# A change to a kernel

A Trainium2 kernel in raw Bass. Each change is traced through the code before it is run; then its result is given, and at the end why.

## The inputs

From the reference program:

~~~python
D_MODEL = 1024
BATCH = 1
SEQ = 1024
DEPTH = 2
DEC_BATCH = 8
DEC_SEQ = 4
PAST_LEN = 1024
PAGE_SIZE = 128
HEAD_DIM = 128
N_MEM = 256
ML_HEADS = 4
ML_W = ML_HEADS * HEAD_DIM
ML_CHUNK = 128
GM_GROUPS = 4
GM_GW = 128
GM_W = GM_GROUPS * GM_GW
GM_CHUNK = 128
AT_HEADS = 8
AT_KV_HEADS = 2
AT_W = AT_HEADS * HEAD_DIM
KV_W = AT_KV_HEADS * HEAD_DIM
IDX_HEADS = 8
IDX_DIM = 64
TOPK_MAX = 256
Q_BLOCK = 128
XA_HEADS = 4
XA_W = XA_HEADS * HEAD_DIM
ROPE_THETA = 500000.0
ROPE_FRAC = 4
NORM_EPS = 1e-6
N_EVEN = (DEPTH + 1) // 2
N_ODD = DEPTH // 2
EVEN_SPLITS = (ML_W, ML_W, ML_W, ML_W, ML_HEADS, ML_HEADS, ML_W,
               GM_W, GM_W, GM_W,
               XA_W, XA_W)
ODD_SPLITS = (AT_W, KV_W, KV_W, AT_W,
              IDX_HEADS * IDX_DIM, IDX_HEADS, IDX_DIM,
              XA_W, XA_W)
EVEN_IN = sum(EVEN_SPLITS)
ODD_IN = sum(ODD_SPLITS)
EVEN_OUT = ML_W + GM_W + XA_W
ODD_OUT = AT_W + XA_W
kernel_name = 'hybrid_mlstm_gmlp_dsa_decoder_step'
~~~

The reference program's inputs, by name, type and shape:

~~~text
x_prompt: float32 [1, 1024, 1024]
x_sample: float32 [8, 4, 1024]
state_mlstm_C: float32 [1, 8, 4, 128, 128]
state_mlstm_n: float32 [1, 8, 4, 128]
state_mlstm_m: float32 [1, 8, 4]
cache_attn_k: float32 [1, 80, 128, 2, 128]
cache_attn_v: float32 [1, 80, 128, 2, 128]
cache_idx_k: float32 [1, 80, 128, 64]
cache_mem_k: float32 [2, 8, 256, 4, 128]
cache_mem_v: float32 [2, 8, 256, 4, 128]
page_table: int32 [8, 8]
mem_prompt: float32 [1, 256, 1024]
norm_even: float32 [1, 1024]
w_in_even: float32 [1, 1024, 5128]
b_if_even: float32 [1, 8]
mlstm_hnorm: float32 [1, 512]
gmlp_ln_g: float32 [1, 512]
gmlp_ln_b: float32 [1, 512]
gmlp_w: float32 [1, 4, 128, 128]
gmlp_b: float32 [1, 4, 128]
w_out_even: float32 [1, 1536, 1024]
norm_odd: float32 [1, 1024]
w_in_odd: float32 [1, 1024, 4168]
attn_qn: float32 [1, 128]
attn_kn: float32 [1, 128]
w_out_odd: float32 [1, 1536, 1024]
w_mem_kv: float32 [2, 1024, 1024]
mem_qn: float32 [2, 128]
mem_kn: float32 [2, 128]
~~~

## The kernel

This version passes the check below. Parts that the changes do not touch are left out, as marked.

~~~python
import concourse.bass as bass
from concourse import mybir
from contextlib import ExitStack
import numpy as np
F32 = mybir.dt.float32
F32R = mybir.dt.float32r
ALU = mybir.AluOpType
ACT = mybir.ActivationFunctionType
AX = mybir.AxisListType
P = 128
D = 1024
KC = D // P
# ... lines 13 to 21 left out
QH, KVH = 8, 2
# ... lines 23 to 146 left out
    at = 3584 + CW * (q - EARLY_SLICES[0])
# ... lines 148 to 150 left out
    at = 2 * k - 2 if k else NEXT_SLOT
# ... lines 152 to 155 left out
def out_project(nc, c, a):
# ... lines 157 to 160 left out
    with Stage(nc, "out0") as s:
# ... lines 162 to 290 left out
        def _(act):
# ... lines 292 to 319 left out
            for t in range(2):
                if t:
                    act.wait_ge(sqd, 1)
                A(junk, x(t), ACT.Square, accum_out=c.ssq[:, t:t + 1]).then_inc(sqd, 1)
# ... lines 324 to 330 left out
        def _(dve):
# ... lines 332 to 347 left out
            def scale(t):
# ... lines 349 to 366 left out
            for t in range(2, TILES):
                lower(t + 1)
                sums(t)
                if t in (3, 4):
                    scale(t - 3)
# ... lines 372 to 377 left out
def index_memory(c, L):
    c.bias = L.sb("bias", [P, bias_at(TILES)])
# ... lines 380 to 438 left out
def layer0_front(nc, c, a, o):
# ... lines 440 to 444 left out
    RING, RAW, ST, WM = RING_EVEN, 4, 3, 4
    UNITS = len(ORDER) * T1
# ... lines 447 to 451 left out
    with Stage(nc, "layer0") as s:
# ... lines 453 to 459 left out
        S, X = s.sb("scratch", [P, 7232]), c.scratch
# ... lines 461 to 484 left out
        mss, mx, tot = ([s.sb(f"{n}{u}", [P, NH]) for u in range(2)] for n in ("mem_rstd", "mem_max", "mem_total"))
# ... lines 486 to 490 left out
        bias = s.sb("bias", [P, 1])
        before, fade = s.sb("m_before", [NH, 16]), s.sb("fade", [NH, 16])
# ... lines 493 to 540 left out
        squ, red, rs, qt, qe, sc, nm, ex, pt, pa, pd, od, yd, rcp = (s.sem(n) for n in (
            "mem_squares", "mem_sums", "mem_rstd_made", "mem_q_transposed", "mem_qT_copied", "mem_scores", "mem_neg_max",
            "mem_exps", "mem_p_transposed", "mem_pT_by_act", "mem_pT_by_dve", "mem_mixed", "mem_y", "mem_reciprocals"))
        cc_in, masked, sc2, pn, pm, vmix = [s.sem("cached_in", 2)] + [s.sem(n) for n in (
            "masked", "cached_scores", "p_normed", "p_masked", "values_mixed")]
# ... lines 546 to 602 left out
        def _(sp):
# ... lines 604 to 651 left out
            def loads_rows():
                sp.dma_start(bias[0:NH, :], a["b_if_even"][0, 0:NH].unsqueeze(1)).then_inc(par_in, 16)
                sp.dma_start(bias[32:32 + NH, :], a["b_if_even"][0, NH:2 * NH].unsqueeze(1)).then_inc(par_in, 16)
# ... lines 655 to 1075 left out
        def _(pe):
# ... lines 1077 to 1153 left out
            def turn():
                pe.wait_ge(rows_d, 1)
                pe.wait_ge(ex, TILES)
# ... lines 1157 to 1175 left out
            def scores(t):
                pe.wait_ge(qe, t + 1)
                if t:
                    pe.wait_ge(ex, t)
# ... lines 1180 to 1185 left out
            def turned(t):
                pe.wait_ge(ex, t + 1)
# ... lines 1188 to 1193 left out
            def mix(t):
                pe.wait_ge(pa, t + 1)
                pe.wait_ge(pd, t + 1)
                if t:
                    pe.wait_ge(yd, t)
                for g in range(NH):
                    for i in range(MC):
                        ins = T.matmul(psA[:, 512 + P * g:512 + P * g + P], prT[:, MC * g + i, :],
                                       c.vals[0][:, i, P * g:P * g + P], start=(i == 0), stop=(i == MC - 1))
                ins.then_inc(od, 1)
            def mems():
# ... lines 1205 to 1208 left out
                for j in range(TILES):
# ... lines 1210 to 1215 left out
                    mix(j)
                    yield
            def cacheds():
                queries(TILES)
                yield
                for n in range(NB + 1):
                    if n:
                        pe.wait_ge(cc_in[(n - 1) % 2], 16 * ((n - 1) // 2 + 1))
                        if n == 1:
                            pe.wait_ge(masked, 1)
# ... lines 1226 to 1393 left out
        def _(act):
# ... lines 1395 to 1413 left out
            def square(j):
# ... lines 1415 to 1420 left out
                A(junk[0:rows, :], x[u][0:rows, :], ACT.Square, accum_out=ssq[0:rows, u:u + 1]).then_inc(sqd, 1)
# ... lines 1422 to 1446 left out
            def keys():
                yield
                yield
                for p in range(16):
# ... lines 1451 to 1453 left out
                    if p % 8 == 7:
                        act.wait_ge(kkt, l + 1)
                        act.wait_ge(kg_in, 48)
                        for i in range(MC):
                            A(c.keysT[l][:, :, P * i:P * i + P], heads(psC[:, 512 * i:512 * i + 512]), ACT.Copy, scale=qn2[:, l:l + 1])\
# ... lines 1459 to 1467 left out
            def rows():
                act.wait_ge(lse, 1)
                A(f, f, ACT.Exp, scale=-1.0).then_inc(lsd, 1)
                act.wait_ge(lsd, 1)
                A(f, f, ACT.Ln, bias=1.0).then_inc(lsd, 1)
# ... lines 1473 to 1477 left out
                A(R[32:32 + NH, :], R[32:32 + NH, :], ACT.Exp).then_inc(rexp, 1)
                A(R[64:64 + NH, :], m, ACT.Exp, scale=-1.0).then_inc(rexp, 1)
                A(R[96:96 + NH, :], R[96:96 + NH, :], ACT.Exp).then_inc(rexp, 1)
                A(fade[:, :], fade[:, :], ACT.Exp).then_inc(rexp, 1)
# ... lines 1482 to 1487 left out
            def front(t):
# ... lines 1489 to 1493 left out
                else:
                    A(qTs, heads(psA[:, 0:NH * SMP]), ACT.Copy, scale=qn2[:, 0:1]).then_inc(qe, 1)
            def exps(t):
# ... lines 1497 to 1500 left out
                if t == TILES:
                    A(pr[:, 0:MEM], psB[:, 0:MEM], ACT.Exp, bias=rows_mx[:, :], scale=rows_rstd[:, :], accum_out=rows_tot[:, :]).then_inc(ex, 1)
                    return
                for g in range(NH):
                    ins = A(pr[0:rows, MEM * g:MEM * g + MEM], psB[:, MEM * g:MEM * g + MEM], ACT.Exp,
                            bias=mx[u][0:rows, g:g + 1], scale=mss[u][0:rows, g:g + 1], accum_out=tot[u][0:rows, g:g + 1])
                ins.then_inc(ex, 1)
# ... lines 1508 to 1533 left out
            def state():
# ... lines 1535 to 1538 left out
                A(sZ, sZ, ACT.Exp).then_inc(zex, 1)
# ... lines 1540 to 1554 left out
            def inter_of(i):
                act.wait_ge(lmm, i + 1)
                act.wait_ge(hd_, i)
                for h in range(NH):
                    ins = A(num[:, h, :], psC[:, pair(psC, h)], ACT.Copy, scale=col(TILE[i], W_, h))
                ins.then_inc(ind, 1)
            def exps_of(i):
                act.wait_ge(zz, i + 1)
                A(Z, Z, ACT.Exp).then_inc(zex, 1)
# ... lines 1564 to 1590 left out
        def _(dve):
# ... lines 1592 to 1632 left out
            def norms():
                def scale(j):
# ... lines 1635 to 1651 left out
                scale(0)
# ... lines 1653 to 1656 left out
                scale(1)
# ... lines 1658 to 1661 left out
                scale(2)
                yield
                for j in range(2, T1):
# ... lines 1665 to 1671 left out
                    if j + 1 < T1:
                        scale(j + 1)
# ... lines 1674 to 1703 left out
            def rows():
# ... lines 1705 to 1709 left out
                link(V.tensor_scalar(lf, gates[32:32 + NH, :], bias[32:32 + NH, 0:1], None, ALU.add))
                V.scalar_tensor_tensor(f, lf, -1.0, lf, ALU.mult, ALU.max).then_inc(lse, 1)
                link(V.tensor_scalar(li, li, bias[0:NH, 0:1], None, ALU.add))
# ... lines 1713 to 1753 left out
            def sums(t):
                u, rows = t % 2, rows_in(t)
                dve.wait_ge(squ, t + 1)
                if t >= 2:
                    dve.wait_ge(ex, t - 1)
                V.tensor_reduce(mss[u][0:rows, :], heads(sq[0:rows, :]), AX.X, ALU.add).then_inc(red, 1)
            def maxima(t):
                u, rows = t % 2, rows_in(t)
                dve.wait_ge(sc, t + 1)
                if t >= 2:
                    dve.wait_ge(ex, t - 1)
# ... lines 1765 to 1768 left out
                link(V.tensor_reduce(mx[u][:, :], heads(psB[:, :]), AX.X, ALU.max))
                dve.wait_ge(rs, t + 1)
                V.scalar_tensor_tensor(mx[u][0:rows, :], mx[u][0:rows, :], -1.0, mss[u][0:rows, :], ALU.mult, ALU.mult).then_inc(nm, 1)
# ... lines 1772 to 1776 left out
            def outs_of(t):
                u = t % 2
                dve.wait_ge(ex, t + 1)
                V.reciprocal(tot[u][:, :], tot[u][:, :]).then_inc(rcp, 1)
# ... lines 1781 to 1783 left out
                for g in range(NH):
                    e = slice(P * g, P * g + P)
                    ins = V.scalar_tensor_tensor(gx[u][:, e], psA[:, 512 + P * g:512 + P * g + P], tot[u][:, g:g + 1],
# ... lines 1787 to 1814 left out
            def cacheds():
# ... lines 1816 to 1821 left out
                ins.then_inc(masked, 1)
# ... lines 1823 to 1828 left out
                dve.wait_ge(ex, T1)
                V.reciprocal(rows_tot[:, :], rows_tot[:, :]).then_inc(rcp, 1)
# ... lines 1831 to 1857 left out
            def h_of(i):
# ... lines 1859 to 1863 left out
                link(V.reciprocal(den[0:rows, :], den[0:rows, :]))
# ... lines 1865 to 2035 left out
def front_plan():
    UNITS = 8 * (TILES + 1)
# ... lines 2038 to 2067 left out
def layer1_front(nc, c, a, o):
    T1, B, FIRST, K, N = TILES + 1, TILES, TOPK // P, TOPK, PAST + NT
    ORDER = ((3, False), (4, False), (7, True), (0, False), (1, False), (2, False), (5, True), (6, True))
    WK, RING, RAW, ST, PAGED = IH + ID, 12, 4, 3, 4
    UNITS = len(ORDER) * T1
    BLOCKS = range(FIRST, B)
    BY_ACT, BY_DVE = (7, 6, 5, 4), (3, 2)
# ... lines 2075 to 2080 left out
    rows_at = lambda i: c.bias[:, bias_at(i):bias_at(i + 1)]
# ... lines 2082 to 2090 left out
    with Stage(nc, "front") as s:
# ... lines 2092 to 2097 left out
        S = c.scratch
# ... lines 2099 to 2109 left out
        kT = [c.bias[:, 1024 * u:1024 * u + 1024] for u in range(PAGED)]
# ... lines 2111 to 2139 left out
        mss, mx, tot = ([s.sb(f"{n}{u}", [P, NH]) for u in range(2)] for n in ("mem_rstd", "mem_max", "mem_total"))
# ... lines 2141 to 2159 left out
        cd, ca, cn, turned, edged, overs, nsd, bd = (s.sem(n) for n in (
            "candidates", "counts_by_act", "counts_by_dve", "rows_turned", "edges", "counts_over", "left_out", "bias"))
        q_in, g_in, ystored = s.sem("q_in", 2), s.sem("gate_in", 2), s.sem("y_stored", 2)
        squ, red, rs, qt, qe, sc, nm, ex, pt, pa, pd, od, yd, rcp, qn_in, pch2 = (s.sem(n) for n in (
# ... lines 2164 to 2166 left out
        cc_in, masked, sc2, pn, pm, vmix = [s.sem("cached_in", 2)] + [s.sem(n) for n in (
            "masked", "cached_scores", "p_normed", "p_masked", "values_mixed")]
# ... lines 2169 to 2362 left out
        def _(pool):
# ... lines 2364 to 2422 left out
            def blocks():
                pool.wait_ge(xs, 1)
                for i in range(FIRST):
                    if i:
                        G.memset(c.bias[:, bias_at(i):bias_at(i) + i * P], 0.0).then_inc(low, 1)
                    G.tensor_copy(c.bias[:, bias_at(i) + i * P:bias_at(i + 1)], c.neg_qk[:, :]).then_inc(low, 1)
# ... lines 2429 to 2502 left out
        def _(pe):
# ... lines 2504 to 2626 left out
            def scores(t):
                pe.wait_ge(qe, t + 1)
                if t:
                    pe.wait_ge(ex, t)
# ... lines 2631 to 2635 left out
            def turned(t):
                pe.wait_ge(ex, t + 1)
# ... lines 2638 to 2643 left out
            def mix(t):
                pe.wait_ge(pa, t + 1)
                pe.wait_ge(pd, t + 1)
                if t:
                    pe.wait_ge(yd, t)
                for g in range(NH):
                    for m in range(MC):
                        ins = T.matmul(psA[:, 512 + P * g:512 + P * g + P], prT[:, MC * g + m, :],
                                       c.vals[1][:, m, P * g:P * g + P], start=(m == 0), stop=(m == MC - 1))
                ins.then_inc(od, 1)
            def mems():
# ... lines 2655 to 2657 left out
                for k in range(TILES + 1):
# ... lines 2659 to 2663 left out
                    if k:
                        mix(k - 1)
# ... lines 2666 to 2668 left out
            def cacheds():
                queries(TILES)
                yield
                for b in range(NB + 1):
                    if b:
                        pe.wait_ge(cc_in[(b - 1) % 2], 16 * ((b - 1) // 2 + 1))
                        if b == 1:
                            pe.wait_ge(masked, 1)
                            pe.wait_ge(ex, TILES)
# ... lines 2678 to 2727 left out
        def _(act):
# ... lines 2729 to 2782 left out
            def square(t):
# ... lines 2784 to 2789 left out
                A(junk[0:rows, :], x[u][0:rows, :], ACT.Square, accum_out=ssq[0:rows, u:u + 1]).then_inc(sqd, 1)
# ... lines 2791 to 2801 left out
            def smps():
# ... lines 2803 to 2809 left out
                for j in range(2):
                    A(xr[j][:, 0:PAST], psX[j][:, :], ACT.Relu, scale=ID ** -0.5).then_inc(xsr, 1)
                for j in range(2):
                    A(tmp[:, j, :], psA[:, 512 * j:512 * j + SMP], ACT.Relu, scale=ID ** -0.5).then_inc(xsr, 1)
                yield
                yield
            def relus():
                for i, hs in PARTS:
                    for h in hs:
# ... lines 2819 to 2821 left out
                        A(xr[h % 2][:, 0:width(i)], psX[h % 2][:, 0:width(i)], ACT.Relu, scale=ID ** -0.5).then_inc(xr_d, 1)
                    yield
            def finds():
                for k in range(ROUNDS):
                    act.wait_ge(cd, k + 1)
                    for i in BY_ACT:
                        j = COL[i]
                        A(flags_at(i), rows_at(i), ACT.Sign, bias=cand[:, j:j + 1], scale=minus[:, j:j + 1] if k else -1.0,
                          accum_out=cnt[:, j:j + 1]).then_inc(ca, 1)
                    yield
                def in_order(i):
                    j = COL[i]
                    A(rows_at(i), rows_at(i), ACT.Copy, scale=sign[:, j:j + 1]).then_inc(turned, 1)
                def above(n, j, rows, x):
                    if n:
                        act.wait_ge(overs, n)
                    A(signs[0:rows, 0:x.shape[-1]], x, ACT.Sign, bias=edge[0:rows, j:j + 1], accum_out=over[0:rows, j:j + 1])\
# ... lines 2839 to 2851 left out
                def left_out(n, v):
                    act.wait_ge(nsd, n + 1)
                    A(v, v, ACT.Copy, scale=NEG).then_inc(bd, 1)
# ... lines 2855 to 2869 left out
            def front(t):
# ... lines 2871 to 2876 left out
                else:
                    A(qTs, heads(psA[:, 0:NH * SMP]), ACT.Copy, scale=qn[:, 0:1]).then_inc(qe, 1)
            def exps(t):
# ... lines 2880 to 2883 left out
                if t == TILES:
                    A(pr[:, 0:MEM], psB[:, 0:MEM], ACT.Exp, bias=rows_mx[:, :], scale=rows_rstd[:, :], accum_out=rows_tot[:, :]).then_inc(ex, 1)
                    return
                for g in range(NH):
                    ins = A(pr[0:rows, MEM * g:MEM * g + MEM], psB[:, MEM * g:MEM * g + MEM], ACT.Exp,
                            bias=mx[u][0:rows, g:g + 1], scale=mss[u][0:rows, g:g + 1], accum_out=tot[u][0:rows, g:g + 1])
                ins.then_inc(ex, 1)
# ... lines 2891 to 2922 left out
            def head_squares():
                def squared(y, ssq, hs, done, at=2048):
                    for j, h in enumerate(hs):
                        ins = A(S[:, at + HD * j:at + HD * j + HD], y[:, HD * h:HD * h + HD], ACT.Square, accum_out=ssq[:, h:h + 1])
                    ins.then_inc(done, 1)
                def scaled(y, ssq, hs):
                    for h in hs:
                        e = slice(HD * h, HD * h + HD)
                        ins = A(y[:, e], y[:, e], ACT.Copy, scale=ssq[:, h:h + 1])
                    return ins
                yield
                yield
                act.wait_ge(k_rows_in, 32)
                for n in range(4):
                    if n >= 2:
                        act.wait_ge(ksq, n - 1)
                    squared(KR, k_ssq, range(4 * n, 4 * n + 4), ksq, 2048 + 512 * (n % 2))
                    yield
                act.wait_ge(q_rows_in[0], 16)
                for n in range(2):
                    act.wait_ge(ksq, n + 3)
                    squared(c.q_rows[0], c.qk_ssq[0], range(4 * n, 4 * n + 4), hsq, 2048 + 512 * n)
                    yield
                act.wait_ge(krs, 1)
                for hs in (range(0, 5), range(5, 10), range(10, 16)):
                    scaled(KR, k_ssq, hs).then_inc(ksc, 1)
                    yield
                act.wait_ge(q_rows_in[1], 16)
                squared(c.q_rows[1], c.qk_ssq[1], range(4), hsq, 3072)
                yield
                act.wait_ge(hsq, 3)
                squared(c.q_rows[1], c.qk_ssq[1], range(4, QH), hsq, 3072)
                yield
                for u in range(2):
                    act.wait_ge(hrs, u + 1)
# ... lines 2958 to 2964 stand in the diff
                    yield
            heads_of_rows = head_squares()
            follow(plan, UNITS, dense, amid, norm=squares(), prep=copies(), smp=smps(), index=relus(), find=finds(), mem=mems(), cached=exps_of_cached(),
                   qk=heads_of_rows, qk_amid=heads_of_rows, copy=copies_of_mems(), cached_copy=cacheds(), decide=idle())
            act.wait_ge(bd, NOW)
        @block.vector
        def _(dve):
            V = nc.vector
            link = Link(dve, dch)
            def slice_w(q):
                chunk, r = q // KC, q % RING
                from_, there = slice_in(q)
                dve.wait_ge(*there)
                if q >= RING:
                    was, k = divmod(q - RING, KC)
                    if k < KC // 2:
                        dve.wait_ge(freed, KC // 2 * was + k + 1)
                    else:
                        dve.wait_ge(mm, T1 * (was + 1))
                if ORDER[chunk][1]:
                    link(V.tensor_scalar(wh[:, r, :], from_[:, :], 0.5, None, ALU.mult))
                    V.scalar_tensor_tensor(wl[:, r, :], from_[:, :], 0.5, wh[:, r, :], ALU.mult, ALU.subtract).then_inc(split_d, 1)
                else:
                    split(V, link, from_[:, :], wh[:, r, :], wl[:, r, :]).then_inc(split_d, 1)
            def finished(n):
                chunk, t = n // T1, tile_at(*divmod(n, T1))
                rows = rows_in(t)
                dve.wait_ge(tanhs, evacuated(n)[1])
                v = st_of(n)[0:rows, :]
# ... lines 2994 to 3030 left out
            def norms():
                def scale(t):
# ... lines 3033 to 3058 left out
                scale(2)
                yield
                for t in range(2, T1):
# ... lines 3062 to 3070 left out
                    if t + 1 < T1:
                        scale(t + 1)
# ... lines 3073 to 3105 left out
            def adds():
                for i, hs in PARTS:
# ... lines 3108 to 3117 left out
                    if hs[-1] == IH - 1:
                        own = c.bias[:, bias_at(i + 1) - P:bias_at(i + 1)]
# ... lines 3120 to 3139 left out
            def limits():
                for i in BLOCKS:
                    j = COL[i]
                    n = width(i)
                    nonneg, neg = (n - 2 * K + 1, 2 * K - 1 - n) if i in BY_ACT else (n - K, K - 1)
                    V.memset(limit[:, j:j + 1], float(nonneg))
                    V.memset(base_k[:, j:j + 1], float(neg))
                    V.memset(spread[:, j:j + 1], float(nonneg - neg))
# ... lines 3148 to 3170 left out
            def finds():
# ... lines 3172 to 3174 left out
                for k in range(ROUNDS):
                    for j, rows, v, to in mine:
                        ins = V.tensor_scalar(to, v, cand[0:rows, j:j + 1], 0.0, ALU.is_lt, ALU.add, accum_out=cnt[0:rows, j:j + 1])
# ... lines 3178 to 3197 left out
                for n, i in enumerate(BY_ACT):
# ... lines 3199 to 3201 left out
                    link(V.tensor_scalar(mask, v, pref[:, j:j + 1], 0.0, ALU.is_le, ALU.add, accum_out=cnt[:, j:j + 1]))
# ... lines 3203 to 3216 left out
                def tied(n):
# ... lines 3218 to 3223 left out
                    link(V.tensor_scalar(e, v, at, 0.0, ALU.is_equal, ALU.add, accum_out=ties[0:rows, j:j + 1]))
# ... lines 3225 to 3249 left out
            def sums(t):
                u, rows = t % 2, rows_in(t)
                dve.wait_ge(squ, t + 1)
                if t >= 2:
                    dve.wait_ge(ex, t - 1)
                V.tensor_reduce(mss[u][0:rows, :], heads(sq[0:rows, :]), AX.X, ALU.add).then_inc(red, 1)
            def maxima(t):
                u, rows = t % 2, rows_in(t)
                dve.wait_ge(sc, t + 1)
                if t >= 2:
                    dve.wait_ge(ex, t - 1)
# ... lines 3261 to 3264 left out
                link(V.tensor_reduce(mx[u][:, :], heads(psB[:, :]), AX.X, ALU.max))
                dve.wait_ge(rs, t + 1)
                V.scalar_tensor_tensor(mx[u][0:rows, :], mx[u][0:rows, :], -1.0, mss[u][0:rows, :], ALU.mult, ALU.mult).then_inc(nm, 1)
# ... lines 3268 to 3272 left out
            def outs(t):
                u = t % 2
                dve.wait_ge(ex, t + 1)
                V.reciprocal(tot[u][:, :], tot[u][:, :]).then_inc(rcp, 1)
# ... lines 3277 to 3279 left out
                for g in range(NH):
                    v = slice(P * g, P * g + P)
                    ins = V.scalar_tensor_tensor(gx[u][:, v], psA[:, 512 + P * g:512 + P * g + P], tot[u][:, g:g + 1],
# ... lines 3283 to 3310 left out
            def cacheds():
# ... lines 3312 to 3317 left out
                ins.then_inc(masked, 1)
# ... lines 3319 to 3324 left out
                dve.wait_ge(ex, T1)
                V.reciprocal(rows_tot[:, :], rows_tot[:, :]).then_inc(rcp, 1)
# ... lines 3327 to 3376 left out
def layer1_back(nc, c, a, o):
    T1, L, B = TILES + 1, TILES, TILES
    SC = HD ** -0.5
    QK, H10, N = (QH + KVH) * HD, QH + KVH, PAST + NT
    JOBS, UNITS, AHEAD, RAW = QH * B, 16, 3, 4
# ... lines 3382 to 3389 left out
    block_of = lambda g: ROW_TILES[nth(g)]
    last_job = [max(g for g in range(JOBS) if nth(g) == n) for n in range(B)]
    first_job = [min(g for g in range(JOBS) if nth(g) == n) for n in range(B)]
    width = lambda g: (block_of(g) + 1) * P
    halves = lambda g: [(k, min(512, width(g) - k)) for k in range(0, width(g), 512)]
    first_half = [sum(len(halves(j)) for j in range(g)) for g in range(JOBS + 1)]
    START = [0, 1, 8, 16, 24, 32, 40]
    TURN = [7, 8, 9, 9, 9, 9, 9]
    STEPS = [[(p, s - START[p]) for p in range(PREPS) if 0 <= s - START[p] < TURN[p] + 3] for s in range(57)]
    TURNED = lambda p: 2 * p + 1 if p else 2
    SPLITS = [[w, w + 1] for w in range(0, 8, 2)] + [[w] for w in range(8, 2 * OUT_CHUNKS)]
    unit = lambda u: (u // 8, u // 4 % 2, u % 4)
    seq_of = lambda u: 4 * (u // 8) + u % 4
    plan = back_plan()
    with Stage(nc, "back") as s:
        with Stage(nc, "back_first") as first:
            G = first.sb("smp", [P, 2 * OUT_CHUNKS * D])
            F = first.sb("scratch", [P, 6304])
        wh, wl = (s.sb(n, [P, OUT_CHUNKS, D], F32R) for n in ("w_hi", "w_lo"))
        yt = [s.sb(f"yT{u}", [P, 3072], F32R) for u in range(2)]
        s.sb("scratch_end", [P, 160])
        X = c.scratch
        s.sb("kT", [P, KVH * SEQ])
        kT, qT1 = c.kT, s.sb("qT1", [P, 1024])
        v, gc2 = s.sb("v", [P, T1, KVH * HD]), s.sb("gate2", [P, QH * HD])
        kTs = F[:, 6144:6208].rearrange("p (n t) -> p n t", n=KVH)
        own = F[:, 6240:6256].rearrange("p (r b) -> p r b", r=2)
        rt = c.rope
        sm, pT, qT = ([F[:, 1024 * u:1024 * u + 1024] for u in us] for us in ((0, 1, 2), (3, 4), (5,)))
        qT += [qT1[:, :], G[:, 11264:12288]]
        gc = [c.keysT[1][:, :, :].rearrange("p h m -> p (h m)"), c.vals[1][:, :, :].rearrange("p m n -> p (m n)"), gc2[:, :]]
        pT = [t.rearrange("p (k q) -> p k q", q=P) for t in pT]
        qT = [t.rearrange("p (h q) -> p h q", q=P) for t in qT]
        mx, neg, tot, rec = ([F[:, at + w * u:at + w * u + w] for u in range(r)] for at, w, r in (
            (6256, 2, 3), (6262, 1, 3), (6265, 1, 4), (6269, 1, 2)))
        minus = F[:, 6271:6272]
        gam, tmp = c.qk_gam, c.qk_tmp
        rows_ssq = F[:, 6208:6238].rearrange("p (u h) -> p u h", u=3)
        at_rows = lambda p: c.qk_smp if p == 1 else c.q_rows[(p + 1) % 2 if p else 0]
        heads_in = lambda p: H10 if p == 1 else QH
        rows_of = lambda p: at_rows(p)[0:rows_in(PREP[p]), 0:HD * heads_in(p)]
        ssq_of = lambda p: rows_ssq[0:rows_in(PREP[p]), p % 3, 0:heads_in(p)]
        WH, WL = G[:, 0:OUT_CHUNKS * D], G[:, OUT_CHUNKS * D:2 * OUT_CHUNKS * D]
        place = lambda u: u if u < 10 else u - 8
        wide = {r: (WH[:, 2048 + 1024 * (r - 2):2048 + 1024 * (r - 1)] if r < 4 else WL[:, 1024 * r:1024 * r + 1024] if r < 8
                    else WH[:, 4096:5120] if r == 8 else WH[:, 5120:6144]).rearrange("p (n k) -> p n k", n=KVH) for r in range(2, 10)}
        keys_of = lambda u, n: c.raw[KVH * u + n] if u < 2 else wide[place(u)][:, n, :]
        qz = WH[:, 6144:8192].rearrange("p (n b q) -> p n b q", n=KVH, b=NB)
        xr = WH[:, 8192:8192 + 2 * N].rearrange("p (r k) -> p r k", r=2)
        pn = WH[:, 10304:10368].rearrange("p (r k) -> p r k", r=2)
        pnT = WH[0:SMP, 10368:10624].rearrange("p (r q) -> p r q", r=2)
        vp = [of[:, at:at + 2048].rearrange("p (g n) -> p g n", g=PAGES) for of, at in (
            (WL, 0), (WL, 2048), (WH, 0), (WH, 2048), (WL, 4096), (WL, 6144), (WL, 0), (WL, 2048))]
        by_pool = lambda u: (2, 3) if u % 2 == 0 else (3,)
        spT = WL[:, 8192:10240].rearrange("p (r k q) -> p r k q", r=2, k=PAGES)
        gs = WL[0:4 * NT, 10240:12288].rearrange("p (n b d) -> p n b d", n=KVH, b=NB)
        eq, cum = WL[:, 8192:8960], WL[:, 8960:9728]
        ties, need = F[:, 6272:6273], F[:, 6273:6274]
        smx, sneg, stot = F[:, 6274:6280].rearrange("p (r n) -> p r n", r=2), F[:, 6280:6282], F[:, 6282:6284]
        dve_tmp = WL[:, 11520:12032].rearrange("p (j h d) -> p j h d", j=4, h=QH)
        sq_of = lambda p: (WL[:, 10240:11520] if p < 3 else X[:, 2048:3072])[0:rows_in(PREP[p]), 0:HD * heads_in(p)]
        raw = c.raw
        yb, x = ([X[:, at + w * u:at + w + w * u] for u in range(2)] for at, w in ((0, 1536), (3072, D)))
        yh, yl = ([t[:, at:at + 1536].rearrange("p (k q) -> p k q", q=P) for t in yt] for at in (0, 1536))
        psS, psX = s.ps("s", 1024), s.ps("x", 1024)
        psT, psO = c.banks[:, 0:1024], c.banks[:, 1024:2048]
        bankO, bankQ, bankX, bankY = psO[:, 0:512], psO[:, 512:1024], psX[:, 0:512], psX[:, 512:1024]
        kq_in, vp_in, w_in = s.pool_sem("kp_by_pool_in", 4), s.pool_sem("vp_by_pool_in", 3), s.pool_sem("w_in", RAW)
        qk_in, v_in, kst = s.sem("qk_in", 3), s.sem("v_in", 3), s.sem("k_stored")
# ... lines 3459 to 3465 left out
        ss, md, ng, ex, tr, te, od, rc, yd = (s.sem(n) for n in (
            "scores", "masked", "neg_max", "exps", "p_transposed", "pT_copied", "mixed", "reciprocal", "y"))
# ... lines 3468 to 3480 left out
        first_group = [sum(len(groups(j)) for j in range(g)) for g in range(JOBS + 1)]
# ... lines 3482 to 3506 left out
        def _(sp):
# ... lines 3508 to 3565 left out
                for u in range(UNITS + 6):
                    if u + AHEAD < UNITS:
                        load_k(u + AHEAD)
                    if 12 <= u < 14:
                        n = u - 12
                        sp.wait_ge(red, 3)
                        sp.wait_ge(rq2, 1)
                        for t in range(NT):
                            sp.dma_start(gs[4 * t:4 * t + 4, n], by_token(c.h_odd, O_GC, n, t)).then_inc(gs_in, 16)
                    if u == UNITS:
                        sp.wait_ge(sc2, 3)
                    if UNITS <= u < UNITS + 2:
                        load_v(3, range(4 * (u - UNITS), 4 * (u - UNITS) + 4))
                    if u == UNITS + 2:
                        sp.wait_ge(sc2, 4)
                    if UNITS + 2 <= u < UNITS + 4:
                        load_v(5, range(4 * (u - UNITS - 2), 4 * (u - UNITS - 2) + 4))
                    yield
                for w in range(2 * NB):
                    if w == 4:
                        sp.wait_ge(pvd, 1)
                        sp.wait_ge(vq_in[0], 16 * PAGES)
                        load_v(7, range(PAGES))
                    yield
            def jobs():
                for g in range(JOBS + 4):
                    for n in range(B):
                        if g == last_job[n] + (4 if n == B - 1 else 5):
                            store_y(n)
                        if g == last_job[n] + 7 and n + 3 < B:
# ... lines 3596 to 3608 stand in the diff
                    load_x(j)
                while True:
                    yield
            def load_y(j):
                t, u = TILE[j], j % 2
                if j == 0:
                    sp.wait_ge(sst, 16 * 2 * 4)
                    sp.wait_ge(qtr, TURNED(PREPS - 1))
                    sp.wait_ge(kst, 16)
                else:
                    sp.wait_ge(stored[(j - 1) % 3], 16 * ((j - 1) // 3 + 1))
                    if j >= 2:
                        sp.wait_ge(ytr, 3 * (j - 1))
                sp.dma_start(yb[u][0:rows_in(t), :], c.y_odd[cols_in(t), :]).then_inc(y_in[u], 16)
            def load_x(j):
                t, u = TILE[j], j % 2
                if j >= 2:
                    sp.wait_ge(fin[u], 16 * (j // 2))
                sp.dma_start(x[u][0:rows_in(t), :], x_rows(t)).then_inc(x_in[u], 16)
            def store_out(j):
                t, u = TILE[j], j % 2
                if j == T1 - 1:
                    for n, e in enumerate(HALVES):
                        sp.wait_ge(add, j + n + 1)
                        sp.dma_start(out_rows(t)[:, e], x[u][:, e]).then_inc(fin[u], 16)
                    return
                sp.wait_ge(add, j + 1)
                sp.dma_start(out_rows(t), x[u][0:rows_in(t), :]).then_inc(fin[u], 16)
            def outputs():
                yield
# ... lines 3639 to 3651 left out
        def _(pool):
            G = nc.gpsimd
            link = Link(pool, pch)
            def preps():
                G.memset(minus[:, :], -SC).then_inc(made, 1)
# ... lines 3657 to 3730 left out
        def _(pe):
# ... lines 3732 to 3823 left out
                for j, (k, w) in enumerate(halves(g)):
                    m = first_half[g] + j
                    if m >= 2:
                        pe.wait_ge(md, m - 1)
                    T.matmul(psS[:, 512 * (m % 2):512 * (m % 2) + w], qT[n % 3][:, h, :], kT[:, h // 4, k:k + w], start=True, stop=True)\
                        .then_inc(ss, 1)
            def transposes(g):
                pe.wait_ge(ex, g + 1)
                if g == 0:
                    pe.wait_ge(qcp, 4)
                for j, (k, n) in enumerate(groups(g)):
                    before = [e for e in range(g) if len(groups(e)) > j]
                    if before:
                        pe.wait_ge(te, first_group[before[-1]] + j + 1)
                    for q in range(n):
                        ins = T.transpose(psT[:, 512 * j + P * q:512 * j + P * q + P], sm[g % 3][:, P * (k + q):P * (k + q) + P], c.ident[:, :])
                    ins.then_inc(tr, 1)
            def mix(g):
                i, h = block_of(g), head(g)
                pe.wait_ge(te, first_group[g + 1])
                if g:
                    pe.wait_ge(yd, g)
                else:
                    pe.wait_ge(qcp, 4)
                pe.wait_ge(v_in[0], 16)
                if i >= 4:
                    pe.wait_ge(v_in[1], 16)
                for k in range(i + 1):
                    ins = T.matmul(bankO[:, 0:P], pT[g % 2][:, k, :], v[:, k, HD * (h // 4):HD * (h // 4) + HD], start=(k == 0), stop=(k == i))
# ... lines 3853 to 3864 stand in the diff
                t, u = TILE[j], j % 2
                rows = rows_in(t)
                pe.wait_ge(y_in[u], 16 * (j // 2 + 1))
                for m, bank in enumerate(Y_BANKS):
                    if j:
                        pe.wait_ge(ylo, 3 * (j - 1) + m + 1)
                    elif m == 0:
                        pe.wait_ge(te, first_group[JOBS])
                    for k in range(4):
                        at = P * (4 * m + k)
                        ins = T.transpose(bank[:, P * k:P * k + rows], yb[u][0:rows, at:at + P], c.ident[0:rows, 0:rows])
                    ins.then_inc(ytr, 1)
            def product(j):
                rows, u = rows_in(TILE[j]), j % 2
                acc = (psS, psO)[u]
                pe.wait_ge(ylo, 3 * j + 3)
                pe.wait_ge(wsd, 2 * OUT_CHUNKS)
                pe.wait_ge(whi, 2 * OUT_CHUNKS)
                if j == 1:
                    pe.wait_ge(yd, JOBS)
                    pe.wait_ge(qcp, 2 * B)
                elif j:
                    pe.wait_ge(add, j - 1)
                for k in range(0 if j == T1 - 1 else OUT_CHUNKS):
                    for e in HALVES:
                        if j == 0:
                            T.matmul(acc[0:2 * SMP, e], yh[0][:, k, 0:2 * SMP], wh[:, k, e], start=(k == 0), stop=False, skip_group_check=True)
                            ins = T.matmul(acc[0:2 * SMP, e], yh[0][:, k, 0:2 * SMP], wl[:, k, e], start=False, stop=(k == OUT_CHUNKS - 1),
                                           skip_group_check=True)
# ... lines 3894 to 3918 left out
        def _(act):
# ... lines 3920 to 3952 left out
                        if n >= 3:
                            act.wait_ge(ss, first_half[last_job[n - 3] + 1])
                        A(qT[n % 3][:, 4 * j:4 * j + 4, :], heads(bankQ), ACT.Copy).then_inc(qcp, 1)
                    yield
            def smps():
                for _ in range(UNITS):
                    yield
                yield
                yield
                act.wait_ge(sng, 1)
                for gr in range(2):
                    A(xr[:, gr, :], xr[:, gr, :], ACT.Exp, bias=sneg[:, gr:gr + 1], scale=SC, accum_out=stot[:, gr:gr + 1]).then_inc(sex, 1)
                yield
                yield
                for gr in range(2):
                    act.wait_ge(spt, 2 * gr + 1)
                    A(spT[:, gr, 0:4, :], heads(bankX), ACT.Copy).then_inc(spa, 1)
                    yield
                act.wait_ge(spt, 5)
                A(pnT, bankX[0:SMP, 0:2 * P].rearrange("p (r q) -> p r q", r=2), ACT.Copy).then_inc(spa, 1)
                yield
                while True:
                    yield
            def copies(g):
                for j, (k, n) in enumerate(groups(g)):
                    act.wait_ge(tr, first_group[g] + j + 1)
                    if g >= 2 and j == 0:
                        act.wait_ge(od, g - 1)
                    A(pT[g % 2][:, k:k + n, :], psT[:, 512 * j:512 * j + P * n].rearrange("p (k q) -> p k q", q=P), ACT.Copy).then_inc(te, 1)
            def exps(g):
                act.wait_ge(ng, g + 1)
                y = sm[g % 3][:, 0:width(g)]
                A(y, y, ACT.Exp, bias=neg[g % 3][:, :], scale=SC, accum_out=tot[g % 4][:, :]).then_inc(ex, 1)
            def jobs():
                for g in range(JOBS + 4):
                    if 3 <= g < JOBS + 3:
                        copies(g - 3)
                    if g < JOBS:
                        exps(g)
                    if g < 2 * PAGES:
                        b, p = divmod(g, PAGES)
                        act.dma_start(vp[b][:, p, :], value_page(act, b, p)).then_inc(va_in[b], 16)
                    yield
            def late_biases():
                for n, i in enumerate(LATE_TIES):
                    for _ in range(4):
                        yield
                    act.wait_ge(chosen, n + 1)
                    y = c.bias[:, bias_at(i):bias_at(i + 1)]
                    A(y, y, ACT.Copy, scale=NEG).then_inc(biased, 1)
# ... lines 4003 to 4009 stand in the diff
                        k, half = divmod(w, 2)
# ... lines 4011 to 4016 stand in the diff
                    act.wait_ge(mm, j - 1)
                for m, bank in enumerate((psT[:, 0:512], bankX, bankY)):
                    act.wait_ge(ytr, 3 * j + m + 1)
                    A(yh[u][:, 4 * m:4 * m + 4, 0:rows], heads(bank)[:, :, 0:rows], ACT.Copy).then_inc(yhi, 1)
            def outputs():
                yield
                upper(0)
                yield
                for j in range(T1):
                    if j + 1 < T1:
                        upper(j + 1)
                    yield
            follow(plan, 0, None, prep=preps(), smp=smps(), job=jobs(), ties=late_biases(), weights=weights(), out=outputs())
        @block.vector
        def _(dve):
            V = nc.vector
            link = Link(dve, dch)
            def preps():
                for todo in STEPS:
                    for p, step in todo:
                        y, ssq, rows = heads(rows_of(p), heads_in(p)), ssq_of(p), rows_in(PREP[p])
                        if step == 1:
                            dve.wait_ge(squ, p + 1)
                            link(V.tensor_reduce(ssq, heads(sq_of(p), heads_in(p)), AX.X, ALU.add))
                            V.tensor_scalar(ssq, ssq, 1.0 / HD, EPS, ALU.mult, ALU.add).then_inc(red, 1)
                        if p:
                            continue
                        if step == 2:
                            dve.wait_ge(rsd, 1)
# ... lines 4046 to 4052 left out
            def smps():
# ... lines 4054 to 4067 left out
                V.tensor_scalar(sneg[:, :], sneg[:, :], -SC, None, ALU.mult).then_inc(sng, 1)
# ... lines 4069 to 4071 left out
                link(V.reciprocal(stot[:, :], stot[:, :]))
# ... lines 4073 to 4081 left out
                    V.tensor_copy(spT[:, gr, 4:8, :], heads(bankY)).then_inc(spd, 1)
                    yield
                yield
                dve.wait_ge(gs_in, 16 * 2 * 4)
                for w in range(2 * NB):
                    if w % 4 == 3:
                        j = w // 4
                        dve.wait_ge(pvd, j + 1)
                        for i in range(4):
                            y = gs[:, i % 2, 2 * j + i // 2, :]
                            ins = V.tensor_tensor(y, (bankX, bankY)[j % 2][32 * i:32 * i + 4 * NT, 0:P], y, ALU.mult)
                        ins.then_inc(sy, 1)
                    yield
            def masked(g):
                u, i = g % 3, block_of(g)
                if g >= 3:
                    dve.wait_ge(tr, first_group[g - 2])
                if i in LATE_TIES and g == first_job[nth(g)]:
                    dve.wait_ge(biased, LATE_TIES.index(i) + 1)
                for j, (k, n) in enumerate(halves(g)):
                    m = first_half[g] + j
                    dve.wait_ge(ss, m + 1)
                    V.tensor_tensor_reduce(sm[u][:, k:k + n], psS[:, 512 * (m % 2):512 * (m % 2) + n],
                                           c.bias[:, bias_at(i) + k:bias_at(i) + k + n], 1.0, -3.4e38, ALU.add, ALU.max, mx[u][:, j:j + 1]).then_inc(md, 1)
                dve.wait_ge(md, first_half[g + 1])
                if len(halves(g)) == 1:
                    V.tensor_scalar(neg[u][:, :], mx[u][:, 0:1], -SC, None, ALU.mult).then_inc(ng, 1)
                else:
                    V.scalar_tensor_tensor(neg[u][:, :], mx[u][:, 0:1], mx[u][:, 1:2], minus[:, :], ALU.max, ALU.mult).then_inc(ng, 1)
            def y_of(g):
                n, h = nth(g), head(g)
                dve.wait_ge(ex, g + 1)
                V.reciprocal(rec[g % 2][:, :], tot[g % 4][:, :]).then_inc(rc, 1)
                dve.wait_ge(rc, g + 1)
                dve.wait_ge(od, g + 1)
                dve.wait_ge(g_in[n % 3], 16 * (n // 3 + 1))
                e = slice(P * h, P * h + P)
                V.scalar_tensor_tensor(gc[n % 3][:, e], bankO[:, 0:P], rec[g % 2][:, :], gc[n % 3][:, e], ALU.mult, ALU.mult).then_inc(yd, 1)
# ... lines 4120 to 4129 stand in the diff
                    j, w, v = 7 - i, P * (i + 1), c.bias[:, bias_at(i):bias_at(i + 1)]
                    e, m, at = eq[:, 0:w], cum[:, 0:w], c.lowest[:, j:j + 1]
                    link(V.tensor_scalar(e, v, at, 0.0, ALU.is_equal, ALU.add, accum_out=ties[:, :]))
                    yield
                    link(V.tensor_tensor_scan(m, e, e, 0.0, ALU.add, ALU.max))
                    yield
                    link(V.tensor_tensor(need[:, :], ties[:, :], c.over[:, j:j + 1], ALU.subtract))
                    link(V.tensor_scalar(need[:, :], need[:, :], 0.5, float(TOPK) - 0.5 * w, ALU.mult, ALU.add))
                    link(V.scalar_tensor_tensor(m, m, need[:, 0:1], e, ALU.is_gt, ALU.mult))
                    yield
                    link(V.scalar_tensor_tensor(v, v, at, m, ALU.is_lt, ALU.max))
                    dve.sem_inc(chosen, 1)
                    yield
                    yield
            def weights():
                yield
                yield
                for ws in SPLITS:
                    for w in ws:
                        k, half = divmod(w, 2)
                        e = slice(512 * half, 512 * half + 512)
                        dve.wait_ge(whi, w + 1)
                        V.tensor_tensor(wl[:, k, e], raw[w % RAW], wh[:, k, e], ALU.subtract).then_inc(wsd, 1)
                    yield
            def lower(j):
                u, rows = j % 2, rows_in(TILE[j])
                for m, bank in enumerate((psT[:, 0:512], bankX, bankY)):
                    dve.wait_ge(yhi, 3 * j + m + 1)
                    to = yl[u][:, 4 * m:4 * m + 4, 0:rows] if j else yh[0][:, 4 * m:4 * m + 4, SMP:2 * SMP]
                    V.tensor_tensor(to, heads(bank)[:, :, 0:rows], yh[u][:, 4 * m:4 * m + 4, 0:rows], ALU.subtract).then_inc(ylo, 1)
# ... lines 4160 to 4216 left out
        S, H = c.scratch, QH + KVH
# ... lines 4218 to 4292 left out
~~~

## The check

Each version is built for the chip and then run in the instruction-level simulator with its race detector on. The run must end, and the outputs must be finite and agree with the reference within bounds. A version can fail by a data race, a semaphore race, a deadlock, NaN or inf, wrong values, a read of memory that it has not written, or a refusal by the build. The simulator fills memory that was never written with NaN and refuses most reads of bytes that still belong to an earlier tile. The race detector takes semaphore waits and drains, with what follows from them, as order. Queue order serves between TensorE's matmuls and transposes, except in the row-tile case below; on another engine it does not order a compute instruction's write after an earlier compute instruction's read, whatever the distance. It also counts as data races, when nothing orders them, two engines on one PSUM bank and 32-partition quadrant, reads included; two matmuls from different row tiles of one tiling mode into one bank and quadrant; and two Pool instructions in which different Q7 cores both read or both write the same 16 partitions, the cores being counted from each operand's start partition. A wait on an engine's compute instruction covers its earlier compute instructions. Most reads of SBUF or PSUM bytes last written under another tensor's name are refused, padding included.

## Change 1, to the kernel above

~~~diff
--- before.py
+++ after.py
@@ -2958,7 +2958,6 @@
                     for hs in (range(0, 4), range(4, QH)):
                         scaled(c.q_rows[u], c.qk_ssq[u], hs).then_inc(hsc, 1)
                         yield
-                yield
                 act.wait_ge(ktu, 1)
                 A(c.kT[:, :, :].rearrange("p h t -> p (h t)"), c.banks[:, :], ACT.Copy).then_inc(c.kT_made, 1)
                 while True:
@@ -3596,13 +3595,11 @@
                             load_gate(n + 3)
                     yield
             def weights():
-                yield
-                yield
                 sp.wait_ge(sy, 4)
                 for n in range(KVH):
                     for t in range(NT):
                         sp.dma_start(by_token(c.y_odd, 0, n, t), gs[4 * t:4 * t + 4, n]).then_inc(sst, 16)
-                for _ in range(17):
+                for _ in range(19):
                     yield
                 for j in range(2):
                     load_y(j)
@@ -3853,12 +3850,12 @@
                 ins.then_inc(od, 1)
             def jobs():
                 for g in range(JOBS + 4):
-                    if g >= 4:
-                        mix(g - 4)
                     if 3 <= g < JOBS + 3:
                         transposes(g - 3)
                     if g < JOBS:
                         scores(g)
+                    if g >= 4:
+                        mix(g - 4)
                     yield
             Y_BANKS = (psT[:, 0:512], bankX, bankY)
             def turned_y(j):
@@ -4003,7 +4000,6 @@
                     yield
             def weights():
                 yield
-                yield
                 act.wait_ge(sst, 16 * 2 * 4)
                 for ws in SPLITS:
                     for w in ws:
@@ -4011,6 +4007,7 @@
                         act.wait_ge(w_in[w % RAW], 16 * (w // RAW + 1))
                         A(wh[:, k, 512 * half:512 * half + 512], raw[w % RAW], ACT.Copy).then_inc(whi, 1)
                     yield
+                yield
             def upper(j):
                 u, rows = j % 2, rows_in(TILE[j])
                 if j >= 2:
@@ -4120,10 +4117,10 @@
             def jobs():
                 dve.wait_ge(made, 1)
                 for g in range(JOBS + 4):
+                    if g < JOBS:
+                        masked(g)
                     if g >= 4:
                         y_of(g - 4)
-                    if g < JOBS:
-                        masked(g)
                     yield
             def late_ties():
                 for i in LATE_TIES:
~~~

### Trace

1. The diff, in order.
- Layer 1 front, ACT `head_squares`: one `yield` before `act.wait_ge(ktu, 1)` goes; the copy `c.banks` to `c.kT` comes one turn sooner.
- Back, SP `weights`: two yields move from before `sp.wait_ge(sy, 4)` to after the stores (17 becomes 19).
- Back, PE `jobs`: `mix(g - 4)` moves behind `transposes(g - 3)` and `scores(g)`. It touches bankO, pT, psT, psS, od, tr, ss.
- Back, ACT `weights`: one yield moves from before the `sst` wait to the end.
- Back, DVE `jobs`: `masked(g)` now precedes `y_of(g - 4)`. It touches sm, mx, neg, rec, tot, gc, md, ng, rc, yd.

2. `ktu` wait. Could the copy run before the transposes? No: `act.wait_ge(ktu, 1)` still stands directly before it. Whether PE needs a later ACT instruction before raising ktu depends on lines left out; the printed lines show no such cycle.

3. SP `weights`. The waits for sy 4 and the following `sst` increments stay in the same order, only two turns sooner. The turn total is unchanged: 2 + 17 = 19. sy 4 comes from DVE at w = 15. Whether a gate load now sits behind this wait rests on `back_plan`, which is left out; no cycle is visible.

4. ACT `weights`. The sst threshold 16*2*4 = 128 is issued by SP one or more turns before, as its stores moved to its first turn. Each `whi` write still has its w_in wait. The extra final yield keeps the length.

5. PE order, for deadlock. Trip g = 10: transposes(7) needs ex 8 (exps(7), three turns back) and te of job 6. Copies(6) needs od 5, that is mix(4), issued in turn 8. Scores(10) needs md of earlier halves. Mix(6) needs te of job 6 and yd 6, that is y_of(5), which DVE reaches in turn 9. Every item needed is from an earlier turn. On DVE, masked(10) needs tr of job 7 and ss of job 10, both now ahead of mix(6) on PE; y_of(6) then needs od 7, mix(6). Trip g = 4: masked(4) needs tr of job 1 and ss of job 4; y_of(0) needs od 1, mix(0). At g = 64 to 67 only transposes and mixes remain. No cycle arises.

6. PSUM and pT. bankO is written by mix(g-4) after `pe.wait_ge(yd, g)` for its job, so the last reader is finished. Copies(g-3) writes pT[(g-3)%2] after od g-4, which covers mix(g-5), the former reader. These two hold.

7. sm, mx and neg, three slots. Does masked(g) without y_of(g-4) ahead of it overwrite live data? It waits `tr` at first_group[g-2], so transposes(g-3) finished; those waited for ex g-2, so exps(g-3) finished reading neg[g%3], and that came after the ng instruction that read mx. The tr wait closes all three.

8. tot, four slots: `(6265, 1, 4)`. `exps(g)` writes `accum_out=tot[g % 4][:, :]` after only `act.wait_ge(ng, g + 1)`. `y_of(g-4)` reads `tot[g % 4]` with `V.reciprocal(rec[g % 2][:, :], tot[g % 4][:, :])` under its own g, thus the same column. For g = 4 both use tot[0], column 6265. In the former order, y_of(0) stood ahead of masked(4) on DVE, so ng 5 covered that reciprocal. Now DVE issues masked(4), whose last instruction raises ng to 5, and then the reciprocal of y_of(0). ng 5 covers nothing behind it.

9. Does another chain order them? Before exps(4), ACT runs copies(1), which waits for tr of transposes(1); with g < 2 it waits for no od. PE transposes(1) in turn 4 precede mix(0) and have no yd wait behind them. At g = 10, copies(7) waits for od 6, mix(5); mix(5) waited for yd 5, y_of(4). ng 11 covers y_of(5) of DVE's turn 9. The needed one is y_of(6). Its `rc` increment is awaited by DVE only, and its yd 7 first matters to PE mix(7) in turn 11. Nothing orders exps(10)'s write after that read. The same gap exists for every g from 4 to 63.

10. Could the values also go wrong? The reciprocal is short and follows masked(g) directly, while exps(g) runs over at least 128 columns before its accumulator output, so the values may well be right in time; the detector needs order, not timing.

11. Ranking: the unordered write of tot[g%4] against the DVE reciprocal is present on every schedule from job 4. Deadlock through unseen plan lines in steps 2 and 3 is only possible. The forecast is a data race in the back stage between ACT `exps(g)` and DVE `y_of(g - 4)`.

Verdict before the run: it fails with a data race (chance of passing: 4 in 100).

### Result

The version failed with a data race.

~~~text
RaceCondition: Single-core race (core 0)
WRITE(back_first_scratch) without proper synchronization with prior op READ(back_first_scratch) which is DVE instruction #1617, but this WRITE is only synchronized with DVE instructions through #1616.
Prior Instruction I-20022 : DVE Reciprocal wait:S[back_exps]>=1 out=[dt.float32@back_first_scratch_set+6269:[[6304, 128], [1, 1]]] in=[dt.float32@back_first_scratch_set+6265:[[6304, 128], [1, 1]]]  update:S[back_reciprocal]++1
Current Instruction I-19249 : ACT Activation wait:S[back_neg_max]>=5 out=[dt.float32@back_first_scratch_set+1024:[[6304, 128], [1, 1024]], dt.float32@back_first_scratch_set+6265:[[6304, 128], [1, 1]]] in=[dt.float32@back_first_scratch_set+1024:[[6304, 128], [1, 1024]], dt.float32@back_first_scratch_set+6263:[[6304, 128], [1, 1]], 0.08838834764831845, 0] func=ActivationFunctionType.Exp  update:S[back_exps]++1
~~~

## Trying a fix

Step 8 found it: ACT's write, waiting for back_neg_max 5, is exps(4) into column 6265; DVE's read #1617, waiting for back_exps 1, is y_of(0)'s reciprocal. ACT's order stops at #1616. The repair can make exps(g) wait for that reciprocal, keeping the new DVE order.

~~~diff
--- before.py
+++ after.py
@@ -3979,4 +3979,6 @@
             def exps(g):
                 act.wait_ge(ng, g + 1)
+                if g >= 4:
+                    act.wait_ge(rc, g - 3)
                 y = sm[g % 3][:, 0:width(g)]
                 A(y, y, ACT.Exp, bias=neg[g % 3][:, :], scale=SC, accum_out=tot[g % 4][:, :]).then_inc(ex, 1)
~~~

The reciprocal of y_of(g - 4) raises rc to g - 3, so the wait covers the last reader of tot[g % 4]. That reciprocal needs only ex g - 3 and follows masked(g), which exps(g) already awaits, so no cycle appears. The next rc increment follows DVE's own wait on the counted one. sm, pT, neg and rec stay ordered. The remaining risk is a second fault in the moved weights turns, whose plan is left out. Chance of passing: 88 in 100.

The patched version passed the check.

The run confirms that rc g - 3 orders the last read of `tot[g % 4]` before its reuse, and that no deadlock or further race shows under the check; the patched version was not run on a chip. The patch cures the fault and keeps the whole change, but `exps(g)` can no longer overlap the reciprocal of `y_of(g - 4)`. Moving that reciprocal alone ahead of `masked(g)` is another place to mend. No run tested the moved yields alone.

## Why change 1 failed

A wait on an engine's compute instruction covers that instruction and the engine's earlier compute instructions, and nothing behind them; this is the check's rule. Before the change, `y_of(g - 4)` stood ahead of `masked(g)` on DVE, so ng g + 1 also covered the read of the tot column that `exps(g)` refills.

On a chip, ACT and DVE are ordered only by semaphores, so the hazard is real. The reciprocal is one column and exps(4) streams 1024 elements per partition before its sum is complete, so wrong values would be unlikely unless DVE stalled; not run.

The trace in hindsight. Steps 8 and 9 decided it, and the message confirms the pair and the threshold. The patched version keeps the new PE and DVE orders and the moved yields, so the doubts of steps 2 and 3, which rested on left-out lines, are settled under the check, and step 5's finding of no cycle holds there. Its pass also fits step 7, that sm, mx and neg with three slots are covered by the tr wait. Step 10 guessed that values may well be right; no run shows that.

To carry over. When a consumer is moved behind the instruction whose semaphore lets the producer refill a slot, recount every ring that semaphore protected: here a ring of four read four jobs late lost its cover, while the rings guarded by the transposes' semaphore kept theirs.
